# A change to a kernel

A Trainium2 kernel in Tile. Each change is traced through the code before it is run; then its result is given, and at the end why.

## The inputs

From the reference program:

~~~python
D_MODEL = 1024
BATCH = 1
SEQ = 256
DEPTH = 2
D_MIX = D_MODEL
CONV_WIDTH = D_MIX // 4
CONV_GROUPS = 4
CONV_K = 31
MLA_HEADS = 8
MLA_NOPE = 64
MLA_ROPE = 32
MLA_QK = MLA_NOPE + MLA_ROPE
MLA_V = 64
MLA_WIDTH = MLA_HEADS * MLA_V
Q_LORA = 768
KV_LORA = 256
ROPE_THETA = 10000.0
Q_BLOCK = 128
SG_WIDTH = D_MIX - CONV_WIDTH - MLA_WIDTH
SG_HEADS = 4
SG_HEAD_DIM = SG_WIDTH // SG_HEADS
SG_CHUNK = 128
IN_SIZES = (CONV_WIDTH, CONV_WIDTH, CONV_WIDTH,
            Q_LORA, KV_LORA, MLA_ROPE, MLA_WIDTH,
            SG_WIDTH, SG_WIDTH, SG_WIDTH)
IN_COLS = 3 * CONV_WIDTH + Q_LORA + KV_LORA + MLA_ROPE + MLA_WIDTH + 3 * SG_WIDTH
EPS = 1e-6
N_MIXERS = 2
N_A_LAYERS = (DEPTH + N_MIXERS - 1) // N_MIXERS
N_B_LAYERS = DEPTH // N_MIXERS
HG_HEADS = 8
HG_DK = D_MODEL // HG_HEADS
HG_DV = D_MODEL // HG_HEADS
HG_CHUNK = 128
LRU_WIDTH = D_MODEL
LRU_BLOCKS = 4
LRU_BW = LRU_WIDTH // LRU_BLOCKS
CONV_W = 4
CONV_LEFT = 2
LRU_C = 8.0
PEER_HEADS = 8
PEER_NKEYS = 128
def setup_inputs(seed=0):
    out = dict(first_inputs(seed))
    for name, value in second_inputs(seed + 1).items():
        if name != "x":
            out[name + "_2"] = value
    return out
def setup_inputs(seed=0):
    import zlib
    import numpy as np
    out = dict(_drawn_inputs(seed))
    spreads = {}
    factors = {'conv_b': 4.064,
     'conv_ln_g': 3.832,
     'conv_ln_b': 7.373,
     'conv_pw_b': 5.03,
     'q_norm_g': 3.666,
     'qk_q_g': 3.71,
     'qk_k_g': 4.058,
     'sg_ln_g': 8.0,
     'sg_ln_b': 8.0,
     'norm_g_2': 5.044,
     'hg_norm_g_2': 8.0,
     'lru_conv_b_2': 2.864,
     'lru_b_a_2': 41.224,
     'lru_b_x_2': 32.484,
     'final_g_2': 8.646}
    for name, (base, spread) in spreads.items():
        noise = np.random.default_rng([zlib.crc32(name.encode()), seed]).standard_normal(out[name].shape)
        drawn = base * np.exp(spread * noise) if base else spread * noise
        out[name] = __import__('jax').numpy.asarray(drawn.astype(out[name].dtype))
    for name, factor in factors.items():
        out[name] = (out[name] * factor).astype(out[name].dtype)
    return out
~~~

## The kernel

This version passes the check below. Parts that the changes do not touch are left out, as marked.

~~~python
import numpy as np
import concourse.bass as bass
import concourse.bacc as _bacc
import concourse.tile as tile
from concourse import mybir
from concourse.bass_utils import run_bass_kernel_spmd as _run
F32 = mybir.dt.float32
U32 = mybir.dt.uint32
F32R = mybir.dt.float32r
U8 = mybir.dt.uint8
BF16 = mybir.dt.bfloat16
AF = mybir.ActivationFunctionType
ALU = mybir.AluOpType
AX = mybir.AxisListType
P = 128
S = 256
D = 1024
# ... lines 18 to 20 left out
HG_LEVELS = (128, 64, 32, 16, 8, 4, 2, 1)
# ... lines 22 to 27 left out
def _offsets(spec, base=0, layers=1):
    off, at = {}, base
# ... lines 30 to 47 left out
def _pack(i):
# ... lines 49 to 54 left out
        for c0, n in W1_GROUPS:
# ... lines 56 to 77 left out
    a["hgout"] = _groups(i["hg_w_out_2"][0], ((0, 512), (512, 512)))
    a["lruin"] = _groups(i["lru_w_in_2"][0], [(512 * n, 512) for n in range(4)])
    a["lruout"] = _groups(i["lru_w_out_2"][0], ((0, 512), (512, 512)))
# ... lines 81 to 103 left out
    half = 16
# ... lines 105 to 112 left out
class Kernel:
# ... lines 114 to 120 left out
        self.ps = pool("ps", 4, space=bass.MemoryType.PSUM)
        self.acc = pool("acc", 4, space=bass.MemoryType.PSUM)
    def t(self, pool, shape, name, dt=F32, **k):
        return pool.tile(list(shape), dt, name=name, **k)
    def psum(self, shape=(P, 512), name="ps"):
        n = int(np.prod(shape[1:]))
        x = self.ps.tile([P, 512], F32, name="ps")
        x = x[:shape[0], :n]
        if len(shape) == 2:
            return x
        if len(shape) == 3:
            return x.rearrange("p (a b) -> p a b", a=shape[1])
        return x.rearrange("p (a b c) -> p a b c", a=shape[1], b=shape[2])
    def w(self, name, off, n, k=8):
        per = min(k, SLOT // n)
        out = []
        for c in range(0, k, per):
            m = min(per, k - c)
            x = self.wp.tile([P, SLOT], F32, name="w")
            self.nc.sync.dma_start(x[:, :m * n], self.A[name][:, off + c * n:off + (c + m) * n])
            out += [x[:, i * n:(i + 1) * n] for i in range(m)]
        return out
    def pow(self, out, in_, scale, expo):
        nc = self.nc
        nc.gpsimd.tensor_scalar(out, in_, float(scale), EPS, op0=ALU.mult, op1=ALU.add)
# ... lines 146 to 148 left out
        nc.gpsimd.tensor_tensor(out, out, e.to_broadcast(list(out.shape)), op=ALU.pow)
    def rstd(self, out, in_, n):
        self.pow(out, in_, 1.0 / n, self.mhalf)
# ... lines 152 to 170 left out
        self.hT = self.t(k, (P, 8, S), "hT")
# ... lines 172 to 174 left out
    def broadcast_row(self, pool, name, at, n, tile_name):
        x = self.t(pool, (P, n), tile_name)
        r = self.A[name]
        self.nc.scalar.dma_start(x, bass.AP(tensor=r.tensor, offset=r.offset + at, ap=[[0, P], [1, n]]))
        return x
    def ada(self, pool, n):
# ... lines 181 to 183 left out
        cond = self.broadcast_row(pool, "crow", 0, D, "crow")
        nc.scalar.activation(cond, cond, AF.Silu)
        for l, j in self.ada_todo[:n]:
            w = self.t(pool, (P, D), "adaw", bufs=2)
            nc.sync.dma_start(w, self.A[f"ada{l}"][:, j * D:(j + 1) * D])
            junk = self.t(pool, (P, D), "adaj", BF16)
            nc.vector.scalar_tensor_tensor(junk, w, 1.0, cond, op0=ALU.mult, op1=ALU.mult,
                                           accum_out=self.mod[l][:, j:j + 1])
# ... lines 192 to 194 left out
    def ada_done(self, l):
        nc, m = self.nc, self.mod[l]
        b0 = C2["b_ada_2"] + l * 48
        nc.vector.tensor_tensor(m, m, self.cols[:, b0:b0 + 48], op=ALU.add)
        for h in range(2):
            sc = m[:, 24 * h + 8:24 * h + 16]
            g0 = C2["norm_g_2"] + l * 16 + h * 8
            nc.vector.scalar_tensor_tensor(sc, sc, 1.0, self.cols[:, g0:g0 + 8], op0=ALU.add, op1=ALU.mult)
    def gate_rows(self, pool, l, h):
        nc = self.nc
        g = self.t(pool, (P, D), "gate")
        for n in range(2):
            ps = self.psum((P, 4, P))
            for j in range(4):
                c = 24 * h + 16 + 4 * n + j
                nc.tensor.matmul(ps[:, j], self.mod[l][:, c:c + 1].to_broadcast([P, P]), self.ident,
                                 start=True, stop=True)
            nc.scalar.activation(g[:, n * 512:(n + 1) * 512].rearrange("p (j f) -> p j f", j=4), ps, AF.Copy)
        return g
    def col(self, name, j, layer=None):
        at = (C1[(name, layer)] if layer is not None else C2[name]) + j
        return self.cols[:, at:at + 1]
    def row(self, name, n, layer):
        at = R1[(name, layer)] - R1[("conv_pw_b", layer)]
        return self.rows[:, at:at + n]
    def rms_x(self, pool, b):
        nc = self.nc
        rs = self.t(pool, (P, 1), "rs", bufs=2)
        junk = self.t(pool, (P, D), "junk", BF16)
# ... lines 224 to 237 stand in the diff
                elif shift:
                    nc.vector.tensor_scalar(o, ps[:, j], scale(c), shift(c), op0=ALU.mult, op1=ALU.add)
                else:
                    nc.vector.tensor_scalar(o, ps[:, j], scale(c), None, op0=ALU.mult)
    def norm_hT(self, pool, scale, shift=None):
        for b in range(2):
# ... lines 244 to 250 stand in the diff
        k = src.shape[1]
        for j in range(0, nblk, 2):
            m = min(2, nblk - j)
            ps = self.psum((P, 2, S))
            for a in range(m):
                for c in range(k):
                    nc.tensor.matmul(ps[:, a], w[c][:, n0 + (j + a) * P:n0 + (j + a + 1) * P], src[:, c],
                                     start=c == 0, stop=c == k - 1)
            yield j, m, ps
    def proj(self, ps, w, n0, n, b, src=None, start=True, stop=True):
        src = self.hT[:, :, b * P:(b + 1) * P] if src is None else src
        k = src.shape[1]
# ... lines 263 to 275 stand in the diff
        if gain is None:
            nc.vector.tensor_tensor(xs, ps, xs, op=ALU.add)
        else:
            tmp = self.t(self.gp, (P, 512), "addx")
            nc.vector.tensor_tensor(tmp, ps, gain[:, n * 512:(n + 1) * 512], op=ALU.mult)
            nc.vector.tensor_tensor(xs, tmp, xs, op=ALU.add)
    def first_layer(self, l):
        nc, tc = self.nc, self.tc
        with tc.tile_pool(name=f"l{l}", bufs=1) as pl, tc.tile_pool(name=f"m{l}", bufs=2) as pm:
            offs, o = [], 0
            for _, n in W1_GROUPS:
                offs.append(o)
                o += 8 * n
            W = lambda g: self.w(f"win{l}", offs[g], W1_GROUPS[g][1])
            self.norm_hT(pl, lambda c: self.col("norm_g", c, l))
            n_row = R_FINAL // 2
            self.rows = self.broadcast_row(pl, "rows", l * n_row, n_row, "rows")
            y = self.t(pl, (P, 2, D), "y")
            cT = self.t(pl, (P, 8, S), "cT")
            pss = self.acc.tile([P, 4, P], F32, name="acc")
            for g in range(2):
                w = W(g)
                for j, m, ps in self.proj_T(w, 0, 4):
                    sq = self.t(pm, (P, 2, S), "sq")
                    nc.scalar.activation(sq, ps, AF.Square)
                    for a in range(m):
                        f = 4 * g + j + a
                        gain = self.col("q_norm_g", f, l) if f < 6 else self.col("kv_norm_g", f - 6, l)
                        nc.vector.tensor_scalar(cT[:, f], ps[:, a], gain, None, op0=ALU.mult)
                        for b in range(2):
                            nc.tensor.matmul(pss[:, (0 if f < 6 else 2) + b], sq[:, a, b * P:(b + 1) * P],
                                             self.ones[:, :P], start=f == 0 and b == 0, stop=f == 7 and b == 1,
                                             skip_group_check=True)
            wm = self.t(pl, (P, 1024), "wm")
            nc.sync.dma_start(wm, self.A[f"wmid{l}"][:, 6656:7680])
            cr = self.t(pl, (P, 4), "cr")
            nc.vector.tensor_copy(cr, pss[:, :, 0])
            self.rstd(cr[:, 0:2], cr[:, 0:2], 768)
            self.rstd(cr[:, 2:4], cr[:, 2:4], 256)
# ... lines 315 to 317 left out
            pa, pg = [ps for _, _, ps in self.proj_T(w, 0, 4)]
            sg = self.t(pl, (P, 2, S), "sg")
            nc.scalar.activation(sg, pg, AF.Sigmoid)
# ... lines 321 to 324 left out
            for b in range(2):
                ps = self.psum((P, 288))
                self.proj(ps, w, 0, 288, b)
# ... lines 328 to 330 left out
            pu = []
            w = W(3)
            for b in range(2):
                ps = self.psum((P, 512))
                self.proj(ps, w, 0, 512, b)
                pu.append(ps)
            sgu = self.sgu(l, pl, pm, wm, pu)
            sc, rl = self.scores(pl, pm, qT, kT)
            cv = self.conv(l, pl, yp)
            self.ada(pl, 48)
            z = self.t(pl, (P, 2, 768), "z")
            for g, c0, n in ((4, 0, 512), (6, 512, 256)):
                w = W(g)
                for b in range(2):
# ... lines 345 to 370 stand in the diff
        for nm in ("qk_q_g", "qk_k_g"):
            for h in range(2):
                g = self.row(nm, 96, l)[:, 64 + 16 * h:80 + 16 * h][:, None].to_broadcast([P, 2, 16])
                for tn, tab in (("c", self.cos), ("s", self.sin)):
                    x = self.t(pl, (P, 2, 16), f"rt_{nm}_{tn}{h}")
                    nc.vector.tensor_tensor(x, tab, g, op=ALU.mult)
                    tabs[nm, tn, h] = x
        def rope(out, src, nm, b, n):
            bc = lambda x: x[:, b][:, None].to_broadcast([P, n, 16])
            r = [self.t(pm, (P, 8, 16), f"r{i}")[:, :n] for i in range(4)]
            lo, hi = src[:, :, :16], src[:, :, 16:]
            nc.vector.tensor_tensor(r[0], lo, bc(tabs[nm, "c", 0]), op=ALU.mult)
            nc.vector.tensor_tensor(r[1], hi, bc(tabs[nm, "s", 1]), op=ALU.mult)
            nc.vector.tensor_tensor(r[2], lo, bc(tabs[nm, "s", 0]), op=ALU.mult)
            nc.vector.tensor_tensor(r[3], hi, bc(tabs[nm, "c", 1]), op=ALU.mult)
            nc.vector.tensor_tensor(out[:, :, :16], r[0], r[1], op=ALU.subtract)
            nc.vector.tensor_tensor(out[:, :, 16:], r[2], r[3], op=ALU.add)
        krr = self.t(pl, (P, 2, 32), "krr")
        krs = self.t(pl, (P, 2), "krs")
        for b in range(2):
            rope(krr[:, b][:, None], kr[:, b][:, None], "qk_k_g", b, 1)
            j = self.t(pm, (P, 32), "krj")
            nc.scalar.activation(j, kr[:, b], AF.Square, accum_out=krs[:, b:b + 1])
# ... lines 394 to 398 left out
        for b in range(2):
            cs = lambda c: cT[:, c, b * P:(b + 1) * P]
            q = self.t(pm, (P, 8, 96), "q")
            for n in range(2):
                ps = self.psum((P, 384))
# ... lines 404 to 406 left out
                nc.scalar.activation(q[:, 4 * n:4 * n + 4], ps.rearrange("p (a b) -> p a b", a=4), AF.Copy,
                                     scale=cr[:, b:b + 1])
            k = self.t(pm, (P, 8, 96), "k")
            for n in range(2):
                ps = self.psum((P, 512))
# ... lines 412 to 415 left out
                nc.scalar.activation(k[:, 4 * n:4 * n + 4, :64], kv[:, :, :64], AF.Copy, scale=cr[:, 2 + b:3 + b])
                nc.scalar.activation(v[:, b, 4 * n:4 * n + 4], kv[:, :, 64:], AF.Copy, scale=cr[:, 2 + b:3 + b])
            sq = self.t(pm, (P, 8, 96), "sq8", bufs=1)
            ssq = self.t(pm, (P, 2, 8), "ssq")
            nc.vector.tensor_tensor(sq, q, q, op=ALU.mult)
            nc.vector.tensor_reduce(ssq[:, 0], sq, axis=AX.X, op=ALU.add)
            sk = self.t(pm, (P, 8, 64), "sk8", bufs=1)
# ... lines 423 to 428 left out
            bc = lambda i, n: ssq[:, i, :, None].to_broadcast([P, 8, n])
# ... lines 430 to 434 left out
            for src, dst, gn, at in ((q, qT, "gq", b), (k, kT, "gk", 1 - b)):
                for n in range(2):
# ... lines 437 to 439 left out
                    if n:
                        nc.scalar.activation(dst[:, 4 * n:4 * n + 4, at], ps, AF.Copy,
                                             scale=self.col(gn, 0, l)[:96])
# ... lines 443 to 446 left out
    def scores(self, pl, pm, qT, kT):
        nc = self.nc
        scale = 96.0 ** -0.5
        sc = self.t(pl, (P, 8, 3, P), "sc")
        rl = self.t(pl, (P, 8, 2), "rl")
        mask3 = self.mask[:, None].to_broadcast([P, 2, P])
        for h in range(8):
# ... lines 454 to 463 left out
            nc.scalar.activation(sc[:, h, 0], sc[:, h, 0], AF.Exp, scale=scale, bias=nm[:, 0:1],
                                 accum_out=rl[:, h, 0:1])
            nc.scalar.activation(sc[:, h, 1:], sc[:, h, 1:], AF.Exp, scale=scale, bias=nm[:, 1:2],
                                 accum_out=rl[:, h, 1:2])
        nc.vector.reciprocal(rl, rl)
        return sc, rl
    def values(self, pm, sc, rl, v, y):
        nc = self.nc
        po = [[self.acc.tile([P, 4, P], F32, name="acc") for _ in range(2)] for _ in range(2)]
        for h in range(8):
            ps = self.psum((P, 3, P))
            for a in range(3):
                nc.tensor.transpose(ps[:, a], sc[:, h, a], self.ident)
            pT = self.t(pm, (P, 3, P), "pT")
            if h % 2:
                nc.scalar.activation(pT, ps, AF.Copy)
            else:
                nc.vector.tensor_copy(pT, ps)
            vv = [v[:, b, h - h % 2:h - h % 2 + 2].rearrange("p a d -> p (a d)") for b in range(2)]
            o = [po[b][h // 4][:, h % 4] for b in range(2)]
            nc.tensor.matmul(o[0], pT[:, 0], vv[0], start=True, stop=True)
            nc.tensor.matmul(o[1], pT[:, 1], vv[1], start=True, stop=False)
            nc.tensor.matmul(o[1], pT[:, 2], vv[0], start=False, stop=True)
        for b in range(2):
            yv = y[:, b, 256:768].rearrange("p (h d) -> p h d", h=8)
            for g in range(2):
                for e in range(2):
                    hs = slice(4 * g + e, 4 * g + 4, 2)
                    nc.vector.tensor_tensor(yv[:, hs], po[b][g][:, e::2, e * 64:(e + 1) * 64],
                                            rl[:, hs, b:b + 1].to_broadcast([P, 2, 64]), op=ALU.mult)
    def conv(self, l, pl, yp):
        nc = self.nc
        cv = self.t(pl, (P, 2, S), "cv")
        o = [None, None]
        for j in range(31):
            for f in range(2):
                dst = cv[:, f] if j == 30 else self.t(pl, (P, S), f"cvb{f}", bufs=2)
# ... lines 501 to 508 left out
    def conv_out(self, l, pl, cv, wm, y):
        nc = self.nc
        om = self.t(pl, (P, P), "om")
        nc.vector.memset(om, 1.0 / 256)
        ps = self.psum((P, S))
        for f in range(2):
            nc.tensor.matmul(ps, om, cv[:, f], start=f == 0, stop=f == 1)
        sq = self.t(pl, (P, 2, S), "cvs")
        for f in range(2):
            nc.vector.scalar_tensor_tensor(cv[:, f], ps, -1.0, cv[:, f], op0=ALU.mult, op1=ALU.add)
            nc.scalar.activation(sq[:, f], cv[:, f], AF.Square)
        ps = self.psum((P, 2, P))
        for b in range(2):
            for f in range(2):
                nc.tensor.matmul(ps[:, b], sq[:, f, b * P:(b + 1) * P], om, start=f == 0, stop=f == 1)
        rs = self.t(pl, (P, 2), "cvr")
        nc.vector.tensor_copy(rs, ps[:, :, 0])
        self.rstd(rs, rs, 1)
        ps = self.psum((P, 2, P))
        for b in range(2):
            nc.tensor.matmul(ps[:, b], rs[:, b:b + 1].to_broadcast([P, P]), self.ident, start=True, stop=True)
        cz = self.t(pl, (P, 2, S), "cz")
        for f in range(2):
            nc.vector.tensor_tensor(cv[:, f], ps.rearrange("p a b -> p (a b)"), cv[:, f], op=ALU.mult)
            nc.scalar.activation(cz[:, f], cv[:, f], AF.Silu, scale=self.col("conv_ln_g", f, l),
                                 bias=self.col("conv_ln_b", f, l))
        for b in range(2):
            ps = self.psum((P, 256))
            for f in range(2):
                nc.tensor.matmul(ps, cz[:, f, b * P:(b + 1) * P], wm[:, f * 256:(f + 1) * 256],
                                 start=f == 0, stop=f == 1)
            nc.vector.tensor_tensor(y[:, b, :256], ps, self.row("conv_pw_b", 256, l), op=ALU.add)
    def sgu(self, l, pl, pm, wm, pu):
        nc = self.nc
        ws = self.t(pl, (P, 4, P), "ws")
        nc.gpsimd.affine_select(ws, wm[:, 512:].rearrange("p (g t) -> p g t", g=4), pattern=[[0, 4], [1, P]],
                                compare_op=ALU.is_ge, fill=0.0, base=0, channel_multiplier=-1)
        us, gs = [], []
        for b in range(2):
            u = self.t(pm, (P, 256), "u")
            g = self.t(pm, (P, 256), "g")
            mu = self.t(pm, (P, 2), "mu")
            nc.scalar.activation(u, pu[b][:, :256], AF.Gelu_apprx_tanh)
            nc.scalar.activation(g, pu[b][:, 256:], AF.Gelu_apprx_tanh, accum_out=mu[:, 0:1])
            nc.vector.tensor_scalar(mu[:, 0:1], mu[:, 0:1], -1.0 / 256, None, op0=ALU.mult)
            nc.vector.tensor_scalar(g, g, mu[:, 0:1], None, op0=ALU.add)
            junk = self.t(pl, (P, D), "junk", BF16)
            nc.scalar.activation(junk[:, :256], g, AF.Square, accum_out=mu[:, 1:2])
            self.rstd(mu[:, 1:2], mu[:, 1:2], 256)
            nc.vector.scalar_tensor_tensor(g, g, mu[:, 1:2], self.row("sg_ln_g", 256, l), op0=ALU.mult, op1=ALU.mult)
            nc.vector.tensor_tensor(g, g, self.row("sg_ln_b", 256, l), op=ALU.add)
            us.append(u)
            gs.append(g)
        def mix(y):
            for b in range(2):
                ps = self.psum((P, 4, P))
                for h in range(4):
                    nc.tensor.matmul(ps[:, h], ws[:, h], gs[b][:, (h // 2) * P:(h // 2 + 1) * P], start=True, stop=True)
                for h in range(4):
                    nc.vector.scalar_tensor_tensor(y[:, b, 768 + h * 64:768 + (h + 1) * 64],
                                                   ps[:, h, (h % 2) * 64:(h % 2 + 1) * 64],
                                                   self.col("sg_b", h, l), us[b][:, h * 64:(h + 1) * 64],
                                                   op0=ALU.add, op1=ALU.mult)
        return mix
# ... lines 573 to 575 left out
    def hgrn(self):
        nc, tc, A = self.nc, self.tc, self.A
        with tc.tile_pool(name="hg", bufs=1) as pl, tc.tile_pool(name="hgm", bufs=2) as pm:
            self.gp = pm
            self.mod_hT(pl, 0, 0)
            gate = self.gate_rows(pl, 0, 0)
            lb = self.t(pl, (P, 8), "lb")
            oml = self.t(pl, (P, 8), "oml")
            raw = self.cols[:, C2["hg_lb_2"]:C2["hg_lb_2"] + 8]
            nc.vector.tensor_tensor(lb, raw, raw, op=ALU.subtract)
            nc.scalar.activation(lb, lb, AF.Exp)
            nc.vector.reciprocal(oml, lb)
            nc.vector.tensor_tensor(lb, lb, oml, op=ALU.mult)
            nc.vector.tensor_tensor(lb, lb, lb, op=ALU.subtract)
            nc.vector.tensor_scalar(oml, lb, -1.0, 1.0, op0=ALU.mult, op1=ALU.add)
            self.levels = self.t(pl, (P, 8, P), "levels", U8)
            lv = self.t(pl, (P, 2, D), "hv")
            nc.sync.dma_start(lv[:, 0], A["consts"][:, K_LEV:K_LEV + 8 * P])
# ... lines 594 to 686 stand in the diff
                    for tb in range(2):
# ... lines 688 to 709 stand in the diff
            self.gp = pm
            self.mod_hT(pl, 1, 0)
            gate = self.gate_rows(pl, 1, 0)
            lam = self.cols[:, C2["lru_lam_2"]:C2["lru_lam_2"] + 16]
            spc = self.t(pl, (P, 16), "spc")
            tmp = self.t(pl, (P, 16), "spt")
            nc.scalar.activation(spc, lam, AF.Abs)
            nc.scalar.activation(spc, spc, AF.Exp, scale=-1.0)
            nc.scalar.activation(spc, spc, AF.Ln, bias=1.0)
            nc.vector.tensor_scalar(tmp, lam, -1.0, 0.0, op0=ALU.mult, op1=ALU.max)
            nc.vector.tensor_tensor(spc, spc, tmp, op=ALU.add)
            nc.vector.tensor_scalar(spc, spc, -8.0, None, op0=ALU.mult)
            xp = self.t(pl, (P, 8, S + 4), "xp")
            nc.gpsimd.memset(xp[:, :, 0:2], 0.0)
            nc.gpsimd.memset(xp[:, :, S + 2:], 0.0)
            yg = self.t(pl, (P, 8, S), "yg")
            xc = self.t(pl, (P, 8, S), "xc")
            for n in range(4):
                w = self.w("lruin", n * 4096, 512)
                for j, m, ps in self.proj_T(w, 0, 4):
                    f = 4 * n + j
                    if n < 2:
                        nc.scalar.activation(xp[:, f:f + 2, 2:2 + S], ps, AF.Copy)
                        for a in range(2):
                            c = f + a
                            for t in range(4):
                                wc = self.col("lru_conv_w_2", t * 8 + c)
                                if t == 0:
                                    nc.vector.tensor_scalar(xc[:, c], xp[:, c, 0:S], wc,
                                                            self.col("lru_conv_b_2", c), op0=ALU.mult, op1=ALU.add)
                                else:
                                    nc.vector.scalar_tensor_tensor(xc[:, c], xp[:, c, t:t + S], wc, xc[:, c],
# ... lines 742 to 783 stand in the diff
        for p in range(2):
            s = sc[:, p]
            s2 = self.t(pm, (P, P), "s2")
            nc.vector.max(tv[:, h, p, :8], s)
            nc.vector.max_index(ti[:, p, :8], tv[:, h, p, :8], s)
            nc.vector.match_replace(s2, tv[:, h, p, :8], s, -3e38)
            nc.vector.max(tv[:, h, p, 8:], s2)
            nc.vector.max_index(ti[:, p, 8:], tv[:, h, p, 8:], s2)
        nc.gpsimd.tensor_copy(tif[:, h], ti)
        cand = self.t(pm, (P, 16, 16), "cand")
        nc.vector.tensor_tensor(cand, tv[:, h, 0, :, None].to_broadcast([P, 16, 16]),
                                tv[:, h, 1, None, :].to_broadcast([P, 16, 16]), op=ALU.add)
        s = cand.rearrange("p a b -> p (a b)")
# ... lines 797 to 802 left out
    def topk_slots(self, b, pm, tif, ts, tp, outT):
# ... lines 804 to 807 left out
        nc.vector.tensor_tensor(w, ts, ts[:, :, 0:1].to_broadcast([P, 8, 16]), op=ALU.subtract)
        nc.scalar.activation(w, w, AF.Exp)
        nc.vector.tensor_reduce(sm, w, axis=AX.X, op=ALU.add)
        nc.vector.reciprocal(sm, sm)
        nc.vector.tensor_tensor(w, w, sm[:, :, None].to_broadcast([P, 8, 16]), op=ALU.mult)
        ids = []
        for half in range(2):
            pi = self.t(pm, (P, 8, 16), "pi", U32)
            if half == 0:
# ... lines 817 to 821 left out
            oh = self.t(pm, (P, 8, 16, 16), "oh", bufs=1)
            nc.vector.tensor_tensor(oh, pf[:, :, :, None].to_broadcast([P, 8, 16, 16]),
                                    iota16[:, None, None].to_broadcast([P, 8, 16, 16]), op=ALU.is_equal)
            nc.gpsimd.tensor_tensor(oh, oh, tif[:, :, half, None, :].to_broadcast([P, 8, 16, 16]), op=ALU.mult)
            idt = self.t(pm, (P, 8, 16), f"id{half}")
            nc.vector.tensor_reduce(idt, oh, axis=AX.X, op=ALU.add)
            ids.append(idt)
        ps = self.psum((P, 3, P))
        for k, src in enumerate((w, ids[0], ids[1])):
            nc.tensor.transpose(ps[:, k], src.rearrange("p h k -> p (h k)"), self.ident)
        nc.scalar.activation(outT[:, :3, b * P:(b + 1) * P], ps, AF.Copy)
        nc.scalar.activation(outT[:, 3, b * P:(b + 1) * P], ps[:, 1], AF.Copy, scale=-1.0)
    def peer(self, l):
# ... lines 835 to 838 left out
        with tc.tile_pool(name=f"pe{l}", bufs=1) as pl:
# ... lines 840 to 853 left out
            with tc.tile_pool(name=f"ph{l}", bufs=1) as pt:
                self.mod_hT(pt, l, 1)
            with tc.tile_pool(name=f"pt{l}", bufs=1) as pt, tc.tile_pool(name=f"pn{l}", bufs=2) as pn:
# ... lines 857 to 861 left out
                sc = [self.t(pt, (P, 16, P), f"sc{b}") for b in range(2)]
# ... lines 863 to 882 left out
                for b in range(2):
# ... lines 884 to 889 left out
                    for t0 in range(b * P, (b + 1) * P, 16):
                        st = self.t(pn, (P, 8, 16, 16), "st")
# ... lines 892 to 908 left out
                            ps = self.acc.tile([P, 4, 8, 16], F32, name="acc")
# ... lines 910 to 916 left out
            with tc.tile_pool(name=f"po{l}", bufs=2) as po:
                self.gp = po
                gate = self.gate_rows(pl, l, 1)
# ... lines 920 to 935 left out
                acc = [[self.t(self.acc, (P, 512), "acc") for _ in range(2)] for _ in range(2)]
# ... lines 937 to 965 left out
    def final(self, out):
        nc = self.nc
        with self.tc.tile_pool(name="fin", bufs=1) as pl:
# ... lines 969 to 975 left out
def body(nc, tc, A, out, stages=ALL):
    from contextlib import ExitStack
    with ExitStack() as ctx:
        k = Kernel(nc, tc, A, ctx)
        k.setup()
        for s in stages:
            if s in ("l0", "l1"):
                k.first_layer(int(s[1]))
            if s in ("hg", "lru", "p0", "p1") and k.ada_todo:
                with tc.tile_pool(name="ada", bufs=1) as pa:
# ... lines 986 to 1004 left out
~~~

## The check

Each version is built for the chip and then run in the instruction-level simulator with its race detector on. The run must end, and the outputs must be finite and agree with the reference within bounds. A version can fail by a data race, a semaphore race, a deadlock, NaN or inf, wrong values, a read of memory that it has not written, or a refusal by the build. The simulator fills memory that was never written with NaN and refuses most reads of bytes that still belong to an earlier tile. Tile gives a tile its slot at its first write; tiles of one tag take their slots in the order in which the code first writes them, while other ready work may be reordered; a deadlock over slots is found when the kernel is built.

## Change 1, to the kernel above

~~~diff
--- before.py
+++ after.py
@@ -224,14 +224,15 @@
         nc.scalar.activation(junk, self.x[:, b], AF.Square, accum_out=rs)
         self.rstd(rs, rs, D)
         return rs
-    def transposed(self, src, dst, b, scale, shift=None):
-        nc = self.nc
-        for c4 in range(0, 8, 4):
-            ps = self.psum((P, 4, P))
-            for j in range(4):
+    def transposed(self, src, dst, scale, shift=None, c0=0, n=8):
+        nc = self.nc
+        for c4 in range(0, n, 4):
+            m = min(4, n - c4)
+            ps = self.psum((P, m, P))
+            for j in range(m):
                 nc.tensor.transpose(ps[:, j], src[:, (c4 + j) * P:(c4 + j + 1) * P], self.ident)
-            for j in range(4):
-                c = c4 + j
+            for j in range(m):
+                c = c0 + c4 + j
                 o = dst[:, c]
                 if j % 2:
                     nc.scalar.activation(o, ps[:, j], AF.Identity, scale=scale(c), bias=shift(c) if shift else 0.0)
@@ -244,7 +245,7 @@
             rs = self.rms_x(pool, b)
             xn = self.t(pool, (P, D), "xn", bufs=2)
             self.nc.vector.tensor_scalar(xn, self.x[:, b], rs, None, op0=ALU.mult)
-            self.transposed(xn, self.hT[:, :, b * P:(b + 1) * P], b, scale, shift)
+            self.transposed(xn, self.hT[:, :, b * P:(b + 1) * P], scale, shift)
     def proj_T(self, w, n0, nblk, src=None):
         nc = self.nc
         src = self.hT if src is None else src
@@ -263,13 +264,22 @@
         for c in range(k):
             self.nc.tensor.matmul(ps, src[:, c], w[c][:, n0:n0 + n],
                                   start=start and c == 0, stop=stop and c == k - 1)
-    def out_proj(self, name, yT, gain=None):
+    def out_proj(self, name, yT, order=range(8), last=2, gain=None):
+        nc = self.nc
         ws = [self.w(name, n * 4096, 512) for n in range(2)]
+        acc = [[self.acc.tile([P, 512], F32, name="acc") for _ in range(2)] for _ in range(2)]
+        order = list(order)
+        def mm(c, b, n):
+            nc.tensor.matmul(acc[b][n], yT[b][:, c], ws[n][c], start=c == order[0], stop=c == order[-1])
+        for c in order[:-last]:
+            for b in range(2):
+                for n in range(2):
+                    mm(c, b, n)
         for b in range(2):
             for n in range(2):
-                ps = self.psum((P, 512))
-                self.proj(ps, ws[n], 0, 512, b, yT[b])
-                self.add_x(b, n, ps, gain)
+                for c in order[-last:]:
+                    mm(c, b, n)
+                self.add_x(b, n, acc[b][n], gain)
     def add_x(self, b, n, ps, gain):
         nc = self.nc
         xs = self.x[:, b, n * 512:(n + 1) * 512]
@@ -345,26 +355,25 @@
                     ps = self.psum((P, n))
                     self.proj(ps, w, 0, n, b)
                     nc.scalar.activation(z[:, b, c0:c0 + n], ps, AF.Silu)
-            sgu(y)
-            self.values(pm, sc, rl, v, y)
-            self.conv_out(l, pl, cv, wm, y)
-            yT = []
-            for b in range(2):
-                ss = self.t(pm, (P, 3), "bss")
-                for k, (c0, n) in enumerate(((256, 512), (768, 256), (0, 256))):
+            yT = [self.t(pl, (P, 8, P), "xn", bufs=2) for _ in range(2)]
+            def branch(c0, n):
+                for b in range(2):
                     ys = y[:, b, c0:c0 + n]
                     zs = z[:, b, c0 - 256:c0 - 256 + n] if c0 else zc[:, b]
                     nc.vector.tensor_tensor(ys, ys, zs, op=ALU.mult)
                     junk = self.t(pl, (P, D), "junk", BF16)
-                    nc.scalar.activation(junk[:, :n], ys, AF.Square, scale=float(n) ** -0.5,
-                                         accum_out=ss[:, k:k + 1])
-                self.rstd(ss, ss, 1)
-                for k, (c0, n) in enumerate(((256, 512), (768, 256), (0, 256))):
-                    ys = y[:, b, c0:c0 + n]
-                    nc.vector.tensor_scalar(ys, ys, ss[:, k:k + 1], None, op0=ALU.mult)
-                yT.append(self.t(pl, (P, 8, P), "xn", bufs=2))
-                self.transposed(y[:, b], yT[b], b, lambda c: self.col("branch_norm_g", c, l))
-            self.out_proj(f"wout{l}", yT)
+                    ss = self.t(pm, (P, 1), "bss")
+                    nc.scalar.activation(junk[:, :n], ys, AF.Square, accum_out=ss)
+                    self.rstd(ss, ss, n)
+                    nc.vector.tensor_scalar(ys, ys, ss, None, op0=ALU.mult)
+                    self.transposed(ys, yT[b], lambda c: self.col("branch_norm_g", c, l), None, c0 // P, n // P)
+            sgu(y)
+            branch(768, 256)
+            self.conv_out(l, pl, cv, wm, y)
+            branch(0, 256)
+            self.values(pm, sc, rl, v, y)
+            branch(256, 512)
+            self.out_proj(f"wout{l}", yT, (6, 7, 0, 1, 2, 3, 4, 5), 4)
     def attention_in(self, l, pl, pm, cT, cr, kr):
         nc = self.nc
         tabs = {}
@@ -594,93 +603,97 @@
             nc.vector.tensor_copy(self.levels, lv[:, 0].rearrange("p (a b) -> p a b", a=8))
             v = self.t(pl, (P, 2, D), "hv")
             g = self.t(pl, (P, 2, D), "hgg")
-            o = self.t(pl, (P, 2, D), "ho")
-            for n in range(4):
+            def vg(n):
                 w = self.w("hgin", 8 * 3072 + n * 4096, 512)
                 for b in range(2):
                     ps = self.psum((P, 512))
                     self.proj(ps, w, 0, 512, b)
                     if n < 2:
-                        nc.vector.tensor_copy(v[:, b, n * 512:(n + 1) * 512], ps)
+                        nc.scalar.activation(v[:, b, n * 512:(n + 1) * 512], ps, AF.Copy)
                     else:
                         nc.scalar.activation(g[:, b, (n - 2) * 512:(n - 1) * 512], ps, AF.Silu)
             big, tiny = 2.0 ** 60, 2.0 ** -60
-            for hp in range(4):
+            vw = lambda x, m: x.rearrange("p a s -> p (a s)").rearrange("p (n h m) -> p n h m", h=2, m=m)
+            def project(hp):
                 ws = [self.w("hgin", (2 * hp + a) * 3072, 384) for a in range(2)]
                 pss = []
-                for kind in range(3):
+                for kind in (1, 2, 0):
                     ps = self.acc.tile([P, 2, S], F32, name="acc")
                     for a in range(2):
                         for c in range(8):
                             nc.tensor.matmul(ps[:, a], ws[a][c][:, kind * P:(kind + 1) * P], self.hT[:, c],
                                              start=c == 0, stop=c == 7)
                     pss.append(ps)
-                q = self.t(pm, (P, 2, S), "hq")
-                nc.vector.tensor_copy(q, pss[0])
+                return pss
+            def gates(hp, pss):
                 f = self.t(pm, (P, 2, 2, S), "hf")
                 kk = self.t(pm, (P, 2, 2, S), "hk")
+                lf = self.t(pm, (P, 2, 2, S), "hlf")
+                l2 = self.t(pm, (P, 2, 2, S), "hl2", bufs=1)
+                bE = self.t(pm, (P, 2, 2, S), "hbE")
                 for d in range(2):
-                    nc.scalar.activation(f[:, d], pss[1 + d], AF.Sigmoid)
+                    nc.scalar.activation(f[:, d], pss[d], AF.Sigmoid)
                     for a in range(2):
                         h = 2 * hp + a
                         nc.vector.tensor_scalar(f[:, d, a], f[:, d, a], oml[:, h:h + 1], lb[:, h:h + 1],
                                                 op0=ALU.mult, op1=ALU.add)
-                nc.vector.tensor_scalar(kk, f, -1.0, 1.0, op0=ALU.mult, op1=ALU.add)
-                lf = self.t(pm, (P, 2, 2, S), "hlf")
-                l2 = self.t(pm, (P, 2, 2, S), "hl2")
                 nc.vector.tensor_scalar(lf, f, tiny, None, op0=ALU.max)
                 nc.vector.tensor_scalar(l2, f, big, 1.0, op0=ALU.mult, op1=ALU.min)
                 nc.scalar.activation(lf, lf, AF.Ln)
                 nc.scalar.activation(l2, l2, AF.Ln)
+                q = self.t(pm, (P, 2, S), "hq")
+                nc.scalar.activation(q, pss[2], AF.Copy)
+                nc.gpsimd.tensor_scalar(kk, f, -1.0, 1.0, op0=ALU.mult, op1=ALU.add)
                 nc.vector.tensor_tensor(lf, lf, l2, op=ALU.add)
-                bE = self.t(pm, (P, 2, 2, S), "hbE")
                 for d in range(2):
                     for a in range(2):
                         nc.vector.tensor_tensor_scan(bE[:, d, a], self.ones, lf[:, d, a], 0.0, op0=ALU.mult,
                                                      op1=ALU.add)
-                nc.vector.tensor_tensor(bE[:, 1], bE[:, 1], lf[:, 1], op=ALU.subtract)
+                nc.gpsimd.tensor_tensor(bE[:, 1], bE[:, 1], lf[:, 1], op=ALU.subtract)
+                return q, f, kk, bE
+            def attend(q, f, kk, bE):
                 bb, ee = bE[:, 0], bE[:, 1]
                 at = self.t(pm, (P, 2, 2, S), "hat")
-                for li, m in enumerate(HG_LEVELS + (0,)):
+                for li, m in ((0, 128), (1, 64), (8, 0), (7, 1), (6, 2), (5, 4), (4, 8), (3, 16), (2, 32)):
+                    qc = self.t(pm, (P, 2, S), "hqc", bufs=3) if m else q
+                    kc = self.t(pm, (P, 2, S), "hkc", bufs=3)
                     if m == 0:
-                        qc = q
-                        kc = self.t(pm, (P, 2, S), "hkc")
-                        nc.vector.tensor_tensor(kc, kk[:, 0], kk[:, 1], op=ALU.add)
+                        nc.gpsimd.tensor_tensor(kc, kk[:, 0], kk[:, 1], op=ALU.add)
+                    elif m == 1:
+                        Q, Kc, q2 = vw(qc, 1), vw(kc, 1), vw(q, 1)
+                        for h in range(2):
+                            nc.vector.tensor_tensor(Q[:, :, h], q2[:, :, h], vw(f[:, 1 - h], 1)[:, :, h], op=ALU.mult)
+                            nc.scalar.activation(Kc[:, :, h], vw(kk[:, h], 1)[:, :, h], AF.Copy)
                     else:
-                        qc = self.t(pm, (P, 2, S), "hqc")
-                        kc = self.t(pm, (P, 2, S), "hkc")
-                        nb = 2 * S // (2 * m)
-                        vw = lambda x: x.rearrange("p a s -> p (a s)").rearrange("p (n h m) -> p n h m", h=2, m=m)
-                        B, E, Q, Kc = vw(bb), vw(ee), vw(qc), vw(kc)
-                        bc = lambda x: x.to_broadcast([P, nb, m])
+                        B, E, Q, Kc = vw(bb, m), vw(ee, m), vw(qc, m), vw(kc, m)
+                        bc = lambda x: x.to_broadcast([P, S // m, m])
                         rb, re = bc(B[:, :, 0, m - 1:m]), bc(E[:, :, 1, 0:1])
+                        nc.vector.tensor_tensor(Kc[:, :, 0], rb, B[:, :, 0], op=ALU.subtract)
+                        nc.vector.tensor_tensor(Kc[:, :, 1], E[:, :, 1], re, op=ALU.subtract)
                         nc.vector.tensor_tensor(Q[:, :, 1], B[:, :, 1], rb, op=ALU.subtract)
                         nc.vector.tensor_tensor(Q[:, :, 0], re, E[:, :, 0], op=ALU.subtract)
-                        nc.vector.tensor_tensor(Kc[:, :, 0], rb, B[:, :, 0], op=ALU.subtract)
-                        nc.vector.tensor_tensor(Kc[:, :, 1], E[:, :, 1], re, op=ALU.subtract)
+                        nc.scalar.activation(kc, kc, AF.Exp)
                         nc.scalar.activation(qc, qc, AF.Exp)
-                        nc.scalar.activation(kc, kc, AF.Exp)
+                        for h in range(2):
+                            nc.gpsimd.tensor_tensor(Kc[:, :, h], Kc[:, :, h], vw(kk[:, h], m)[:, :, h], op=ALU.mult)
                         nc.vector.tensor_tensor(qc, qc, q, op=ALU.mult)
-                        KF, KB = vw(kk[:, 0]), vw(kk[:, 1])
-                        nc.gpsimd.tensor_tensor(Kc[:, :, 0], Kc[:, :, 0], KF[:, :, 0], op=ALU.mult)
-                        nc.gpsimd.tensor_tensor(Kc[:, :, 1], Kc[:, :, 1], KB[:, :, 1], op=ALU.mult)
                     ps = self.psum((P, 2, 2, P))
                     for a in range(2):
                         for sb in range(2):
                             tb = 1 - sb if m == 128 else sb
                             nc.tensor.matmul(ps[:, a, sb], kc[:, a, sb * P:(sb + 1) * P],
                                              qc[:, a, tb * P:(tb + 1) * P], start=True, stop=True)
-                    if m == 128:
-                        nc.vector.tensor_copy(at[:, :, 0, P:], ps[:, :, 0])
-                        nc.vector.tensor_copy(at[:, :, 1, :P], ps[:, :, 1])
-                    else:
-                        mk = self.levels[:, li - 1][:, None].to_broadcast([P, 2, P])
-                        for sb in range(2):
-                            dst = at[:, :, sb, sb * P:(sb + 1) * P]
-                            if li == 1:
-                                nc.vector.tensor_copy(dst, ps[:, :, sb])
-                            else:
-                                nc.vector.copy_predicated(dst, mk, ps[:, :, sb])
+                    mk = self.levels[:, max(li, 1) - 1][:, None].to_broadcast([P, 2, P])
+                    for sb in range(2):
+                        tb = 1 - sb if m == 128 else sb
+                        dst = at[:, :, sb, tb * P:(tb + 1) * P]
+                        if li < 2:
+                            nc.scalar.activation(dst, ps[:, :, sb], AF.Copy)
+                        else:
+                            nc.vector.copy_predicated(dst, mk, ps[:, :, sb])
+                return at
+            oT = [self.t(pl, (P, 8, P), f"oT{b}") for b in range(2)]
+            def values(hp, at):
                 po = self.psum((P, 2, 2, P))
                 for a in range(2):
                     h = 2 * hp + a
@@ -688,22 +701,28 @@
                         for sb in range(2):
                             nc.tensor.matmul(po[:, tb, a], at[:, a, sb, tb * P:(tb + 1) * P],
                                              v[:, sb, h * P:(h + 1) * P], start=sb == 0, stop=sb == 1)
-                nc.scalar.activation(o[:, :, hp * 256:(hp + 1) * 256],
-                                     po.rearrange("p t a d -> p t (a d)"), AF.Copy)
-            ss = self.t(pl, (P, 2, 8), "hss")
-            for b in range(2):
-                sq = self.t(pl, (P, D), "hsq")
-                nc.vector.tensor_tensor(sq, o[:, b], o[:, b], op=ALU.mult)
-                nc.vector.tensor_reduce(ss[:, b], sq.rearrange("p (h d) -> p h d", h=8), axis=AX.X, op=ALU.add)
-            self.rstd(ss, ss, P)
-            oT = []
-            for b in range(2):
-                nc.vector.tensor_tensor(o[:, b], o[:, b], g[:, b], op=ALU.mult)
-                ov = o[:, b].rearrange("p (h d) -> p h d", h=8)
-                nc.vector.tensor_tensor(ov, ov, ss[:, b, :, None].to_broadcast([P, 8, P]), op=ALU.mult)
-                oT.append(self.t(pl, (P, 8, P), "xn", bufs=2))
-                self.transposed(o[:, b], oT[b], b, lambda c: self.col("hg_norm_g_2", c))
-            self.out_proj("hgout", oT, gate)
+                sq = self.t(pm, (P, 2, 2, P), "hsq")
+                ss = self.t(pm, (P, 2, 2), "hss")
+                o = self.t(pm, (P, 2, 2, P), "ho")
+                nc.scalar.activation(sq, po, AF.Square)
+                nc.vector.tensor_reduce(ss, sq, axis=AX.X, op=ALU.add)
+                self.rstd(ss, ss, P)
+                gp = g[:, :, hp * 256:(hp + 1) * 256].rearrange("p t (a d) -> p t a d", a=2)
+                nc.vector.tensor_tensor(o, po, gp, op=ALU.mult)
+                nc.vector.tensor_tensor(o, o, ss[:, :, :, None].to_broadcast([P, 2, 2, P]), op=ALU.mult)
+                for b in range(2):
+                    self.transposed(o[:, b].rearrange("p a d -> p (a d)"), oT[b],
+                                    lambda c: self.col("hg_norm_g_2", c), None, 2 * hp, 2)
+            pss = project(0)
+            for hp in range(4):
+                st = gates(hp, pss)
+                at = attend(*st)
+                if hp < 3:
+                    pss = project(hp + 1)
+                    for n in ((0, 2), (1,), (3,))[hp]:
+                        vg(n)
+                values(hp, at)
+            self.out_proj("hgout", oT, gain=gate)
     def lru(self):
         nc, tc = self.nc, self.tc
         with tc.tile_pool(name="lr", bufs=1) as pl, tc.tile_pool(name="lrm", bufs=2) as pm:
@@ -742,42 +761,51 @@
                                                                    op0=ALU.mult, op1=ALU.add)
                     else:
                         nc.scalar.activation(yg[:, f - 8:f - 6], ps, AF.Gelu_apprx_tanh)
-            hs = self.t(pl, (P, 8, S), "hs")
-            rr = self.t(pl, (P, 8, S), "rr")
-            ig = self.t(pl, (P, 8, S), "ig")
-            th = self.t(pl, (P, 8, S), "th")
-            for d in range(2):
-                for n in range(4):
-                    w = self.w("lruax", (d * 4 + n) * 1024, 256, 4)
-                    for kind, dst, bn in ((0, rr, "lru_b_a_2"), (1, ig, "lru_b_x_2")):
-                        ps = self.psum((P, 2, S))
-                        for j in range(2):
-                            for c in range(2):
-                                nc.tensor.matmul(ps[:, j], w[kind * 2 + c][:, j * P:(j + 1) * P], xc[:, 2 * n + c],
-                                                 start=c == 0, stop=c == 1)
-                        for j in range(2):
-                            f = 2 * n + j
-                            nc.scalar.activation(dst[:, f], ps[:, j], AF.Sigmoid, bias=self.col(bn, d * 8 + f))
-                for f in range(8):
-                    nc.vector.tensor_scalar(rr[:, f], rr[:, f], spc[:, d * 8 + f:d * 8 + f + 1], None, op0=ALU.mult)
-                nc.scalar.activation(th, rr, AF.Tanh, scale=-1.0)
-                nc.scalar.activation(rr, rr, AF.Exp)
-                sqa = self.t(pl, (P, 8, S), "sqa")
-                nc.vector.tensor_tensor(sqa, rr, rr, op=ALU.mult)
-                nc.vector.scalar_tensor_tensor(th, sqa, 1.0, th, op0=ALU.add, op1=ALU.mult)
-                nc.scalar.activation(th, th, AF.Sqrt)
-                nc.gpsimd.tensor_tensor(ig, ig, xc, op=ALU.mult)
-                nc.vector.tensor_tensor(th, th, ig, op=ALU.mult)
-                for f in range(8):
-                    if d == 0:
-                        nc.vector.tensor_tensor_scan(hs[:, f], rr[:, f], th[:, f], 0.0, op0=ALU.mult, op1=ALU.add)
-                    else:
-                        r2 = self.t(pm, (P, S), "r2")
-                        nc.vector.tensor_tensor_scan(r2[:, ::-1], rr[:, f, ::-1], th[:, f, ::-1], 0.0, op0=ALU.mult,
-                                                     op1=ALU.add)
-                        nc.vector.tensor_tensor(hs[:, f], hs[:, f], r2, op=ALU.add)
-            nc.vector.tensor_tensor(hs, hs, yg, op=ALU.mult)
-            self.out_proj("lruout", [hs[:, :, b * P:(b + 1) * P] for b in range(2)], gate)
+            hs = [self.t(pl, (P, 8, P), f"hs{b}") for b in range(2)]
+            for half in range(2):
+                dirs = []
+                f0 = 4 * half
+                for d in range(2):
+                    rr = self.t(pl, (P, 4, S), "rr", bufs=3)
+                    ig = self.t(pl, (P, 4, S), "ig", bufs=3)
+                    for n in range(2 * half, 2 * half + 2):
+                        w = self.w("lruax", (d * 4 + n) * 1024, 256, 4)
+                        for kind, dst, bn in ((0, rr, "lru_b_a_2"), (1, ig, "lru_b_x_2")):
+                            ps = self.psum((P, 2, S))
+                            for j in range(2):
+                                for c in range(2):
+                                    nc.tensor.matmul(ps[:, j], w[kind * 2 + c][:, j * P:(j + 1) * P],
+                                                     xc[:, 2 * n + c], start=c == 0, stop=c == 1)
+                            for j in range(2):
+                                f = 2 * n + j
+                                nc.scalar.activation(dst[:, f - f0], ps[:, j], AF.Sigmoid,
+                                                     bias=self.col(bn, d * 8 + f))
+                    dirs.append((rr, ig))
+                for d, (rr, ig) in enumerate(dirs):
+                    th = self.t(pl, (P, 4, S), "th", bufs=2)
+                    for f in range(4):
+                        k = d * 8 + f0 + f
+                        nc.vector.tensor_scalar(rr[:, f], rr[:, f], spc[:, k:k + 1], None, op0=ALU.mult)
+                    nc.scalar.activation(th, rr, AF.Tanh, scale=-1.0)
+                    nc.scalar.activation(rr, rr, AF.Exp)
+                    sqa = self.t(pl, (P, 4, S), "sqa")
+                    nc.gpsimd.tensor_tensor(ig, ig, xc[:, f0:f0 + 4], op=ALU.mult)
+                    nc.vector.tensor_tensor(sqa, rr, rr, op=ALU.mult)
+                    nc.vector.scalar_tensor_tensor(th, sqa, 1.0, th, op0=ALU.add, op1=ALU.mult)
+                    nc.scalar.activation(th, th, AF.Sqrt)
+                    nc.vector.tensor_tensor(th, th, ig, op=ALU.mult)
+                    dirs[d] = (rr, th)
+                for f in range(4):
+                    (a0, b0), (a1, b1) = dirs
+                    r = self.t(pm, (P, 2, S), "lr")
+                    nc.vector.tensor_tensor_scan(r[:, 0], a0[:, f], b0[:, f], 0.0, op0=ALU.mult, op1=ALU.add)
+                    nc.vector.tensor_tensor_scan(r[:, 1, ::-1], a1[:, f, ::-1], b1[:, f, ::-1], 0.0, op0=ALU.mult,
+                                                 op1=ALU.add)
+                    nc.vector.tensor_tensor(r[:, 0], r[:, 0], r[:, 1], op=ALU.add)
+                    for b in range(2):
+                        s = slice(b * P, (b + 1) * P)
+                        nc.vector.tensor_tensor(hs[b][:, f0 + f], r[:, 0, s], yg[:, f0 + f, s], op=ALU.mult)
+            self.out_proj("lruout", hs, last=4, gain=gate)
     def topk_head(self, b, h, sc, pm, tv, tif, ts, tp):
         nc = self.nc
         ti = self.t(pm, (P, 2, 16), "ti", U32)
~~~

### Trace

1. The hunks, in order.
- `transposed`: drops `b`, gains `c0`, `n`; PSUM view `(P, m, P)` from tag "ps".
- `norm_hT`: call adapted.
- `out_proj`: four [P,512] "acc" tiles, chunk order `order`, the last `last` chunks done per tile.
- `first_layer`: `yT` (tag "xn", bufs 2) named early; `branch` per column range; "bss" is now [P,1]; `values` moves after `conv_out`.
- `hgrn`: split into `vg`, `project`, `gates`, `attend`, `values`; tags "hqc", "hkc" bufs 3, "hl2" bufs 1, new "oT0", "oT1", "hsq", "hss", "ho" in `pm`; new level order; `vg` calls interleaved.
- `lru`: two halves of 4 chunks; "rr", "ig" bufs 3, "th" bufs 2, "hs0", "hs1", "lr".

2. `transposed` with `c0=6, n=2`: m=2, view 256 columns, reads `src` columns 0..255, writes `dst[:, 6]`, `dst[:, 7]` with `scale(6)`, `scale(7)`. With `c0=2, n=4`: chunks 2..5. Default: 0..7. `norm_hT` passes `scale, shift` in the new positions. Indices agree.

3. `out_proj`: can four open groups disturb each other? Each `acc[b][n]` is 512 fp32, a whole bank, and the pool has 4 slots. `start=c == order[0]`, `stop=c == order[-1]`. For order (6,7,0,1,2,3,4,5), last=4: the first loop runs 6,7,0,1, the second 2,3,4,5; all eight chunks once. The Trainium skill, "PSUM — Partial Sum Buffer", states that a first matmul clears written-bits only in its own bank, so the groups are independent. Slots: in `first_layer` the four `po` tiles hold "acc" until the multiplies into `yv`, which come earlier in program order and need nothing from `out_proj`. No cycle. Both `ws` loads were live together before too; the depth of `wp` is among the lines left out.

4. `branch`: `branch(768,256)` reads `z[:, b, 512:768]`, `branch(256,512)` reads `z[:, b, 0:512]`, `branch(0,256)` reads `zc`. Writers of `y`: `sgu(y)` 768..1023, `conv_out` 0..255, `values` 256..767, each called just ahead of its branch. The old form squared `ys * n**-0.5` and used `rstd(ss, ss, 1)`; the new form uses `rstd(ss, ss, n)`, scale 1/n: the same mean. Two `yT` in two "xn" slots, whose earlier tenants `xn` were released after `norm_hT`. Chunks 6,7,0,1,2..5 are all written. Sound.

5. `project`: kinds (1,2,0) give `pss[0]`, `pss[1]` the gates and `pss[2]` q; `gates` reads `pss[d]` and `pss[2]`. Matches. `project(hp+1)` needs 3 "acc" slots; the previous three are released by the reads in `gates(hp)`. Two groups share a bank, but group a=0 ends before a=1 starts, and only bits are cleared.

6. `gates`: the GpSimd operands `kk`, `f`, `bE`, `lf` are SBUF. `kk = 1 - f` reads `f` after the affine step, and `f` is not overwritten later. Legal and ordered.

7. `attend`, level table: old li for m = 128,64,32,16,8,4,2,1,0 is 0..8. New pairs (0,128),(1,64),(8,0),(7,1),(6,2),(5,4),(4,8),(3,16),(2,32) agree. li=0 and li=1 fill all four blocks of `at` by plain copy first. Broadcast count `S // m` equals old `2*S // (2*m)`. Does the reversed predicated order matter? Only if the masks overlap; their contents are among the lines left out.

8. Level m=1. Old Q half 1: exp(B[1]-B[0]) = forward f at the odd position; new h=1 uses `f[:, 0]`. Old Q half 0: exp(E[1]-E[0]), E exclusive, = backward f at the even position; new h=0 uses `f[:, 1]`. Kc: exp(0) times `kk[:, h]` half h. `f[:, d]` is [P,2,S] contiguous, so `vw` applies. The algebra holds. For m=0, `qc` is `q` and "hqc" takes no slot.

9. `vg` schedule against `values`. hp=0: `vg(0)`, `vg(2)` write `v[..., 0:512]`, `g[..., 0:512]`; `values(0)` reads v 0..255, g 0..255. hp=1: `vg(1)` writes v 512..1023; reads 256..511. hp=2: `vg(3)` writes g 512..1023; reads 512..767 of both. hp=3: reads 768..1023. Every read has its writer ahead of it. `v` shares tag "hv" with `lv`, released after the copy into `levels`.

10. `values`: `po` is read by ScalarE (`Square`) and by VectorE (`o = po * gp`). Could both touch the bank at once? Both are accesses to one Tile tile from two engines, and the bank tracker serializes such pairs within a tensor. One PSUM input per VectorE op; `gp` is SBUF. `ss` is [P,2,2], reduced over d, `rstd(..., P)`. `oT[b]` chunks 2hp, 2hp+1 cover 0..7 over four trips. `po` plus two transpose tiles fit in 4 "ps" slots.

11. Space in `hgrn`, per partition. `pm` old: hq 4, hf 8, hk 8, hlf 8, hl2 8, hbE 8, hat 8, hqc 4, hkc 4, addx 4 = 64 KiB. New: hl2 4, hqc 6, hkc 6, hsq 4, ho 4, hss small, rest equal = 72 KiB. `pl`: "ho" 8 and "hsq" 4 go, "oT0/1" add 8. Net about +4 KiB. The total cannot be formed from the printed lines. `lru` shrinks: rr 12, ig 12, th 8, sqa 4, lr 4 against 8+8+8+8+2.

12. `lru` slots. half 0: `rr` takes 2 of 3 slots, both live until the scans at f=3; `th` takes 2 of 2, same life. half 1: d=0 takes the third `rr` slot, d=1 waits for half 0's d=0 tile, whose last read is a scan earlier in program order. `th` of half 1 waits likewise. "sqa" (1 slot) is released by the `scalar_tensor_tensor` of its own d. All waits point backward in program order.

13. `lru` indices. half 1: n=2,3, f=4..7, `dst[:, f - 4]` = 0..3; bias `d*8+f`; `spc` k = d*8+4+f; `ig *= xc[:, 4:8]`. `r[:, 0]` forward, `r[:, 1, ::-1]` backward, summed, times `yg[:, f0+f, s]` into `hs[b][:, f0+f]`. All eight chunks are written before their matmul. The GpSimd multiply has SBUF operands only.

14. No certain fault came out of steps 2 to 13. Remaining open points: mask overlap (step 7), SBUF growth (step 11), and slot cycles from scheduler reordering with long-held "acc" and `ws` tiles. The riskiest new access is the read of `g[:, :, 512:768]` in `values(2)`, closed by `for n in ((0, 2), (1,), (3,))[hp]: vg(n)` running `vg(3)` just before it. The forecast is a pass.

Verdict before the run: it passes the check (chance of passing: 70 in 100).

### Result

The version passed the check.

## Why change 1 passed

A near version read memory that it had not written, or went out of bounds:

~~~text
RuntimeError: Attempt to read data for sbuf tensor hgg_2632 (id: 600) accessed memory that's potentially conflicting with
  - cT_1376 (line 124, 
~~~

From that version to this one:

~~~diff
--- before.py
+++ after.py
@@ -720,7 +720,6 @@
                 if hp < 3:
                     pss = project(hp + 1)
-                    vg(hp)
-                    if hp == 0:
-                        vg(3)
+                    for n in ((0, 2), (1,), (3,))[hp]:
+                        vg(n)
                 values(hp, at)
             self.out_proj("hgout", oT, gain=gate)
~~~

The tightest place is the interleaving of `vg` with `values` in `hgrn`. `vg(n)` writes 512 columns: n=0 and 1 fill `v` 0..511 and 512..1023, n=2 and 3 fill `g` through `g[:, b, (n - 2) * 512:(n - 1) * 512]`. `values(hp)` reads `g[:, :, hp * 256:(hp + 1) * 256]` and the same columns of `v`. The deciding rule comes from the code and the check: here, every column of `g` and `v` that `values` reads needs an earlier writer under the same tile name. `for n in ((0, 2), (1,), (3,))[hp]: vg(n)` meets it: `vg(0)` and `vg(2)` precede `values(0)`, `vg(1)` and `vg(3)` precede `values(2)`.

The near version ran `vg(hp)`, plus `vg(3)` at hp=0. That first write gave `g` its slot but filled only columns 512..1023; `vg(2)` came at hp=2. So `values(0)` read columns 0..255 unwritten, and `values(1)` would read 256..511 likewise. The message names the tile read, `hgg_2632`, and an earlier tenant of the bytes, `cT_1376`; the list is cut off after it. It does not name the instruction; likely it is `nc.vector.tensor_tensor(o, po, gp, op=ALU.mult)` at hp=0. On a chip that multiply would take stale `cT` data as the gate (not run). The simulator pass settles nothing about the chip.

The trace in hindsight. Step 9 decided it, matching each `vg` write to each `values` read. Step 14 named the right line but the read of `g` 512:768; the near version broke at 0:256, covered by `vg(2)`.

Step 11 is false: "`lru` shrinks". Its own figures give 12+12+8+4+4 = 40 KiB against 34, a growth of 6 KiB. Step 1 lists "oT0", "oT1" as "in `pm`"; they are in `pl`.

Steps 3 (`wp` depth), 7 (masks) and 11 (total) rested on left-out lines, step 10 on the builder's bank tracking. The pass settles, for this check, the level order, SBUF space and slot cycles.

To carry over. When the writes that fill a tile are spread over the trips of the loop that reads it, tabulate per trip the columns written so far against the columns read, since the index of the writer and the index of the reader may map to different ranges.
